# A change to a kernel

A Trainium2 kernel in Tile. Each change is traced through the code before it is run; then its result is given, and at the end why.

## The inputs

From the reference program:

~~~python
D_MODEL = 1024
BATCH = 1
SEQ = 1024
DEPTH = 1
CHUNK = 64
N_PREV_CHUNKS = 8
BAND_CHUNKS = N_PREV_CHUNKS + 1
N_HEADS = 16
HEAD_DIM = 64
D_ATTN = N_HEADS * HEAD_DIM
D_CONV = D_MODEL
CONV_WIDTH = 3
MAX_REL = 256
D_FF = 4 * D_MODEL
N_BRANCHES = 2
EPS = 1e-6
NEG_INF = -1e30
kernel_name = "chunk_causal_hybrid_attn_shortconv_block"
_drawn_inputs = setup_inputs
def setup_inputs(seed: int = 0) -> dict:
    key = jax.random.key(seed)
    ks = jax.random.split(key, 20)
    f32 = jnp.float32
    d_in = 3 * D_ATTN + 3 * D_CONV
    return {
        "x": jax.random.normal(ks[0], (BATCH, SEQ, D_MODEL), f32),
        "norm1_g": 1.0 + 0.05 * jax.random.normal(ks[1], (D_MODEL,), f32),
        "w_in": jax.random.normal(ks[2], (D_MODEL, d_in), f32) * D_MODEL ** -0.5,
        "q_norm_g": 1.0 + 0.05 * jax.random.normal(ks[3], (HEAD_DIM,), f32),
        "k_norm_g": 1.0 + 0.05 * jax.random.normal(ks[4], (HEAD_DIM,), f32),
        "rel_bias": 0.5 * jax.random.normal(ks[5], (N_HEADS, 2 * MAX_REL + 1), f32),
        "conv_w": jax.random.normal(ks[6], (CONV_WIDTH, D_CONV), f32) * CONV_WIDTH ** -0.5,
        "conv_b": 0.02 * jax.random.normal(ks[7], (D_CONV,), f32),
        "w_attn_proj": jax.random.normal(ks[8], (D_ATTN, D_MODEL), f32) * D_ATTN ** -0.5,
        "w_conv_proj": jax.random.normal(ks[9], (D_CONV, D_MODEL), f32) * D_CONV ** -0.5,
        "w_gate": jax.random.normal(ks[10], (D_MODEL, N_BRANCHES * D_MODEL), f32) * D_MODEL ** -0.5,
        "b_gate": 0.02 * jax.random.normal(ks[11], (N_BRANCHES * D_MODEL,), f32),
        "w_out": jax.random.normal(ks[12], (D_MODEL, D_MODEL), f32) * D_MODEL ** -0.5,
        "norm2_g": 1.0 + 0.05 * jax.random.normal(ks[13], (D_MODEL,), f32),
        "w_up": jax.random.normal(ks[14], (D_MODEL, D_FF), f32) * D_MODEL ** -0.5,
        "w_down": jax.random.normal(ks[15], (D_FF, D_MODEL), f32) * D_FF ** -0.5,
    }
def setup_inputs(seed=0):
    import zlib
    import numpy as np
    out = dict(_drawn_inputs(seed))
    spreads = {}
    factors = {'q_norm_g': 8.0, 'k_norm_g': 8.0, 'conv_b': 5.523, 'b_gate': 8.0}
    for name, (base, spread) in spreads.items():
        noise = np.random.default_rng([zlib.crc32(name.encode()), seed]).standard_normal(out[name].shape)
        drawn = base * np.exp(spread * noise) if base else spread * noise
        out[name] = __import__('jax').numpy.asarray(drawn.astype(out[name].dtype))
    for name, factor in factors.items():
        out[name] = (out[name] * factor).astype(out[name].dtype)
    return out
~~~

## The kernel

This version passes the check below. Parts that the changes do not touch are left out, as marked.

~~~python
from contextlib import ExitStack
import concourse.bass as bass
import concourse.tile as tile
from concourse import mybir
from concourse._compat import with_exitstack
from concourse.masks import make_identity
F32 = mybir.dt.float32
F32R = mybir.dt.float32r
AF = mybir.ActivationFunctionType
ALU = mybir.AluOpType
AX = mybir.AxisListType
PSUM = bass.MemoryType.PSUM
DRAM = bass.MemoryType.DRAM
P = 128
S = 1024
D = 1024
NH = 16
DH = 64
FF = 4096
NT = S // P
ND = D // P
HC = 512
EPS = 1e-6
NEG = -1e30
C_BG = 0
C_CW = 16
C_CB = 40
C_GQ = 48
C_GK = 49
C_G1 = 50
C_G2 = 58
NSV = 66
@with_exitstack
def block_kernel(ctx, tc, x, xt, wqkv, wcnv, wgate, wcp, wap, wout, wup, wdown,
# ... lines 35 to 43 stand in the diff
    make_identity(nc, ident)
    ones = const.tile([P, P], F32, name="ones")
    nc.gpsimd.memset(ones[:], 1.0)
    nhalf = const.tile([P, 4], F32, name="nhalf")
    nc.gpsimd.memset(nhalf[:], -0.5)
    gq8 = const.tile([P, 1], F32, name="gq8")
    nc.vector.tensor_scalar(gq8[:], sv[:, C_GQ:C_GQ + 1], DH ** -0.5, None, op0=ALU.mult)
    last = [None]
    def pin(ins):
        if last[0] is not None:
# ... lines 54 to 61 stand in the diff
        return (nc.scalar.copy(hi, src),
                nc.vector.tensor_tensor(lo, src, hi.bitcast(F32), op=ALU.subtract))
    def gate(ins):
        tc.add_manual_dep(ins.ins, last[0].ins.name, mybir.DependencyInfo(
            mybir.DependencyClass.NoSync, mybir.DependencyReason.DATA), reason="order")
        return ins
    def fetch_w(src, shape, name, pool=None):
        raw = (pool or wp[0]).tile([P] + shape, F32, name=f"r_{name}", tag="raw",
                                   bufs=2 if pool else wp[2])
        nc.sync.dma_start(raw[:], src)
        return raw
    def split_w(raw, name, gated=False):
        w = wp[0].tile([P, 2] + list(raw.shape[1:]), F32R, name=f"w_{name}", tag="w", bufs=wp[1])
        ins = split(w[:, 0], w[:, 1], raw[:])
        if gated:
            for i in ins:
                gate(i)
        return w
    def load_w(src, shape, name):
        return split_w(fetch_w(src, shape, name), name)
    def load_t(src, name):
        return [load_w(src[u], [4, P], f"{name}_{u}") for u in range(2)]
    def rstd(y, t, v):
        nc.gpsimd.tensor_tensor(y, v, nhalf[:, :v.shape[1]], op=ALU.pow)
# ... lines 86 to 92 stand in the diff
        return pool.tile([P, HC], F32, name=name, tag=tag)
    def t_stages(src, mov, evac, name, order=None):
        st = {}
        def load():
            st["w"] = load_t(src, name)
        def mm(c, kt):
# ... lines 99 to 123 stand in the diff
    attp = ExitStack()
# ... lines 125 to 134 stand in the diff
        for i in range(parts):
            nc.sync.dma_start(xg[:, i * n:(i + 1) * n], xt[st, :, i * n:(i + 1) * n])
        return xg
    def row_cut(xg, st, parts=1, gated=False):
        so = (st % 4) * P
        h = hT[st // 4]
        n = ND // parts
        for i in range(parts):
            k = slice(i * n, (i + 1) * n)
            g = sv[:, C_G1 + i * n:C_G1 + (i + 1) * n].unsqueeze(2).to_broadcast([P, n, P])
            ins = (nc.vector.tensor_tensor(xg[:, k], xg[:, k], g, op=ALU.mult),)
            ins += split(h[:, 0, k, so:so + P], h[:, 1, k, so:so + P], xg[:, k])
# ... lines 147 to 149 left out
    def row_scale(pool, sts):
        n, a = len(sts), sts[0]
        w = pool.tile([P, 4, 4], F32, name=f"rw{a}", tag="rw")
        ss, v, y, t = (w[:, i, :n] for i in range(4))
        for st in sts:
            xn = pool.tile([P, D], F32, name=f"xn{st}", tag="xn")
            nc.sync.dma_start(xn[:], x[st * P:(st + 1) * P, :])
            nc.scalar.activation(xn[:], xn[:], AF.Square, accum_out=w[:, 0, st - a:st - a + 1])
        nc.gpsimd.tensor_scalar(v, ss, 1.0 / D, EPS, op0=ALU.mult, op1=ALU.add)
        nc.gpsimd.tensor_scalar(rr[:, 1, a:a + n], v, EPS, None, op0=ALU.mult)
        rstd(y, t, v)
        nc.gpsimd.tensor_scalar(t, t, -0.5, 1.5, op0=ALU.mult, op1=ALU.add)
        nc.gpsimd.tensor_tensor(rr[:, 0, a:a + n], y, t, op=ALU.mult)
    PA = [slice(0, DH), slice(DH, P)]
    class Pair:
        pass
    def qkv_stages(p):
        c = Pair()
        c.qq, c.k2, c.qn = [None] * 2, [None] * 2, [None] * 2
        c.raw, c.ws = [None] * 4, [None] * 4
        def fetch(u, pool=None):
            c.raw[u] = fetch_w(wqkv[p, u], [2, 384], f"q{p}_{u}", pool)
        def cut(u, gated=True):
            c.ws[u] = split_w(c.raw[u], f"q{p}_{u}", gated)
        def mm(st, dt):
            hf, s4 = st // 4, st % 4
            def go():
                if st == 0 and dt == 0:
                    c.vt = a1.tile([P, NT, 2, 2, DH], F32R, name=f"vt{p}", tag="vt")
                if s4 == 0 and dt == 0:
                    c.qn[hf] = a1.tile([P, 4, 2, P], F32, name=f"qn{p}_{hf}", tag="qn")
                if dt == 0:
                    c.ps = bank(f"psq{p}_{st}")
                def mms(kt, ps, first, end):
                    for i, j in ps:
                        matmul(c.ps[:, :384], hT[hf][:, i, kt, s4 * P:(s4 + 1) * P],
                               c.ws[kt // 2][:, j, kt % 2, :], first and (i, j) == (0, 0),
                               end and (i, j) == (1, 0))
                if p == 0 and st == 0:
                    mms(dt, ((0, 0), (0, 1)), dt == 0, False)
                    if dt == ND - 1:
                        for kt in range(ND):
                            mms(kt, ((1, 0),), False, kt == ND - 1)
                else:
                    mms(dt, ((0, 0), (0, 1), (1, 0)), dt == 0, dt == ND - 1)
                if dt == ND - 1:
                    evac(st, c.ps)
            return go
        def evac(st, ps):
            hf, s4 = st // 4, st % 4
            qk = ps[:, 0:256].rearrange("p (a b) -> p a b", a=4)
            sq = a1.tile([P, 4, DH], F32, name=f"sq{p}_{st}", tag="sq")
            w = a1.tile([P, 4, 4], F32, name=f"qw{p}_{st}", tag="qw")
            ss, v, y, t = (w[:, i, :] for i in range(4))
            nc.scalar.square(sq[:], qk)
            nc.vector.tensor_reduce(ss, sq[:], axis=AX.X, op=ALU.add)
# ... lines 206 to 222 left out
        def tr_q(hf):
            def go():
                tq = pst.tile([P, HC], F32, name=f"tq{p}_{hf}", tag="tp")
                for s4 in range(4):
                    transpose(tq[:, s4 * P:(s4 + 1) * P], c.qn[hf][:, s4, 0, :])
                hl = a1.tile([P, 2, HC], F32R, name=f"qh{p}_{hf}", tag="qh", bufs=1)
                nc.scalar.activation(hl[:, 0], tq[:], AF.Copy, scale=gq8[:])
                nc.vector.scalar_tensor_tensor(hl[:, 1], tq[:], gq8[:], hl[:, 0].bitcast(F32),
                                               op0=ALU.mult, op1=ALU.subtract)
                c.qq[hf] = [a1.tile([P, 2, HC], F32R, name=f"q{t}{p}_{hf}", tag=f"q{t}")
                            for t in range(2)]
                for t in range(2):
                    for h in range(2):
                        for o in range(2):
                            nc.sync.dma_start(c.qq[hf][t][PA[o], h, :].bitcast(F32),
                                              hl[PA[h], t].bitcast(F32))
            return go
        def tr_k(hf):
            def go():
                tk = pst.tile([P, HC], F32, name=f"tk{p}_{hf}", tag="tp")
                for s4 in range(4):
                    transpose(tk[:, s4 * P:(s4 + 1) * P], c.qn[hf][:, s4, 1, :])
                kh = a1.tile([P, 2, HC], F32R, name=f"kh{p}_{hf}", tag="kh", bufs=1)
                gk = sv[:, C_GK:C_GK + 1]
                nc.scalar.activation(kh[:, 0], tk[:], AF.Copy, scale=gk)
                nc.vector.scalar_tensor_tensor(kh[:, 1], tk[:], gk, kh[:, 0].bitcast(F32),
                                               op0=ALU.mult, op1=ALU.subtract)
                k2 = c.k2[hf] = a1.tile([P, 2, HC], F32R, name=f"k2{p}_{hf}", tag="k2", bufs=3)
                for h in range(2):
                    for t in range(2):
                        nc.sync.dma_start(k2[PA[t], h, :].bitcast(F32), kh[PA[h], t].bitcast(F32))
            return go
        tiles = [[mm(st, dt) for dt in range(ND)] for st in range(NT)]
        return c, fetch, cut, tiles, [[tr_q(hf), tr_k(hf)] for hf in range(2)]
# ... lines 257 to 262 left out
        bt = biast[p, h] = a2.tile([P, 5 * P], F32, name=f"b{p}_{h}", tag="bias")
# ... lines 264 to 266 left out
    def unit_stages(p, c, m, h):
        lo = slice(h * DH, h * DH + DH)
        pr = {}
        def scores(b):
# ... lines 271 to 274 left out
            def go():
                sc = pss.tile([P, 2 * HC], F32, name=f"s{p}_{h}_{i}", tag="s")
                for f in range(2):
                    a, e = max(k0, f * HC), min(k1, (f + 1) * HC)
                    if a < e:
                        o = f * HC
# ... lines 281 to 283 left out
                pt = a2.tile([P, 5 * P], F32, name=f"p{p}_{h}_{i}", tag="pr", bufs=4)
                sm = a2.tile([P, 3], F32, name=f"sm{p}_{h}_{i}", tag="sm", bufs=4)
                pw = pt[:, :w]
                nc.vector.tensor_tensor_reduce(pw, sc[:, k0:k1], biast[p, h][:, 5 * P - w:], -1.0,
                                               3e38, ALU.add, ALU.min, sm[:, 0:1])
                nc.scalar.activation(pw, pw, AF.Exp, bias=sm[:, 0:1], scale=-1.0,
                                     accum_out=sm[:, 1:2])
                nc.vector.reciprocal(sm[:, 2:3], sm[:, 1:2])
                nc.vector.tensor_scalar(pw, pw, sm[:, 2:3], None, op0=ALU.mult)
                pr[b] = (pt, k0)
                if i == NT - 1:
                    load_bias(p + 1, h)
            return go
        j0 = max(0, 2 * m - 4)
        items = [(j, (0, 1)) for j in range(max(0, 2 * m - 3), 2 * m + 1)]
        if 2 * m - 4 >= 0:
            items.append((2 * m - 4, (0,)))
        items.append((2 * m + 1, (1,)))
        groups, n = [[]], 0
        for it in items:
            if n + len(it[1]) > 4:
                groups.append([])
                n = 0
            groups[-1].append(it)
            n += len(it[1])
        st = {"n": 0}
        def tr(g):
            def go():
                tp = pst.tile([P, HC], F32, name=f"tp{p}_{h}_{m}_{g}", tag="tp")
                n = 0
                for j, bs in groups[g]:
                    for b in bs:
                        src, k0 = pr[b]
                        transpose(tp[:, n * P:(n + 1) * P], src[:, j * P - k0:(j + 1) * P - k0])
                        n += 1
                pt = st[g] = a2.tile([P, 2, HC], F32R, name=f"pt{p}_{h}_{m}_{g}", tag="pt", bufs=3)
                split(pt[:, 0, :n * P], pt[:, 1, :n * P], tp[:, :n * P])
            return go
        def pv(g):
            def go():
                if g == 0:
                    st["av"] = psv.tile([P, 2 * P], F32, name=f"av{p}_{h}_{m}", tag="av")
# ... lines 326 to 331 left out
                               st["n"] == 0, st["n"] == 2 * len(items) - 1)
                        st["n"] += 1
                    n += len(bs)
                if g == len(groups) - 1:
                    if m % 2 == 0 and h == 0:
                        c.ao = a2.tile([P, 4 * P], F32, name=f"ao{p}_{m}", tag="ao")
                    tm = a2.tile([DH, 2 * P], F32, name=f"tm{p}_{h}_{m}", tag="tm", bufs=1)
                    nc.scalar.copy(tm[:], av[DH:P, :])
# ... lines 340 to 346 stand in the diff
        vs = [pv(g) for g in range(k)] + [skip] * (3 - k)
        return [scores(0), scores(1)], ts, vs
    now = [0]
    due = {}
    def later(n, f):
        due.setdefault(now[0] + n, []).append(f)
    def step():
# ... lines 354 to 356 left out
    def weave(main, fill):
        done = 0
        for n, f in enumerate(main):
# ... lines 360 to 365 left out
    def plan_weights(fetch, cut):
        for n, u, f in ((18, 0, fetch), (18, 1, fetch), (24, 0, cut), (32, 1, cut),
                        (38, 2, fetch), (38, 3, fetch), (60, 2, cut), (62, 3, cut)):
            later(n, lambda f=f, u=u: f(u))
    QN, VN = [7], [7]
    pairs = [qkv_stages(p) for p in range(NH // 2)]
    cur, fetch, cut, tiles, trs = pairs[0]
    with tc.tile_pool(name="ln1", bufs=2) as ln1:
        xs = {0: row_load(ln1, 0, 2)}
        for u in range(4):
            fetch(u, ln1 if u < 2 else None)
# ... lines 377 to 385 left out
        plan_weights(*pairs[1][1:3])
        banks = [(psmm, "mm")] * 2 + [(pst, "tp")] * 3 + [(psmm, "mm")] * 2 + [(psv, "av")]
        for st in range(NT):
            for n, f in enumerate(tiles[st]):
                f()
                if n == 0:
                    if st + 4 < NT:
                        xs[st + 4] = row_load(ln1, st + 4)
                    if st in (1, 3, 5):
                        row_scale(ln1, list(range(st + 2, min(st + 4, NT))))
                if n == 1 and st + 2 < NT:
# ... lines 397 to 403 left out
        banks = [(psmm, "mm")] * 2
    dg = [None]
    def diag(st):
        def go():
            if st == 0:
                dg[0] = a1.tile([P, NT, P], F32, name="dg", tag="qh", bufs=1)
            gate(nc.vector.tensor_scalar(dg[0][:, st, :], ident[:], rr[:, 0, st:st + 1], None,
                                         op0=ALU.mult))
        return go
    def spread_rows(c):
        def go():
            ps = pst.tile([P, HC], F32, name=f"rb{c}", tag="tp")
            for s4 in range(4):
                matmul(ps[:, s4 * P:(s4 + 1) * P], ones[:], dg[0][:, 4 * c + s4, :], True, True)
            nc.scalar.copy(rb[:, c * HC:(c + 1) * HC], ps[:])
        return go
    att2 = ExitStack()
# ... lines 421 to 432 stand in the diff
    NG = 5
    for p in range(NH // 2):
        nxt = None
        if p + 1 < NH // 2:
            nxt, fetch, cut, tiles, ntrs = pairs[p + 1]
            if p + 2 < NH // 2:
                plan_weights(*pairs[p + 2][1:3])
            fl = sum(tiles, [])
            fill = (fl[:10] + trs[1][:1] + fl[10:14] + trs[1][1:] + fl[14:42] + ntrs[0][:1]
                    + fl[42:46] + ntrs[0][1:] + fl[46:])
            if p == 0:
                for st in range(NT):
# ... lines 445 to 447 left out
        else:
            gs = sum([gate_stages(t) for t in range(NG)], [])
# ... lines 450 to 452 left out
        for m in range(4):
            for h in range(2):
                u = unit_stages(p, cur, m, h)
                if prev is not None:
                    t, v = prev[1], prev[2]
                    main += [u[0][0], t[0], t[1], u[0][1], t[2], v[0], v[1], v[2]]
                else:
                    main += [u[0][0], skip, skip, u[0][1]] + [skip] * 4
                prev = u
        if nxt is None:
            t, v = prev[1], prev[2]
            main += [t[0], t[1], v[0], t[2], v[1], v[2]]
        weave(main, fill)
# ... lines 466 to 612 stand in the diff
    c = np.ascontiguousarray
# ... lines 614 to 624 stand in the diff
    sv = np.concatenate([
        g["b_gate"].reshape(16, P).T,
        g["conv_w"].reshape(24, P).T,
        g["conv_b"].reshape(8, P).T,
        np.tile(g["q_norm_g"], 2)[:, None],
        np.tile(g["k_norm_g"], 2)[:, None],
# ... lines 631 to 639 stand in the diff
    import concourse.bacc as _bacc
    from concourse.bass_utils import run_bass_kernel_spmd as _run
    nc = _bacc.Bacc("TRN2", target_bir_lowering=False, num_devices=1)
    arrays, args = {}, []
    for name, a in _layout(inputs).items():
        arrays[f"in_{name}_dram"] = a
        args.append(nc.dram_tensor(f"in_{name}_dram", a.shape, mybir.dt.from_np(a.dtype),
                                   kind="ExternalInput").ap())
    args.append(nc.dram_tensor("out_0_dram", (D, S), F32, kind="ExternalOutput").ap())
# ... lines 649 to 651 left out
    import numpy as np
    return np.ascontiguousarray(r.results[0]["out_0_dram"].T)[None]
~~~

## The check

Each version is built for the chip and then run in the instruction-level simulator with its race detector on. The run must end, and the outputs must be finite and agree with the reference within bounds. A version can fail by a data race, a semaphore race, a deadlock, NaN or inf, wrong values, a read of memory that it has not written, or a refusal by the build. The simulator fills memory that was never written with NaN and refuses most reads of bytes that still belong to an earlier tile. Tile gives a tile its slot at its first write; tiles of one tag take their slots in the order in which the code first writes them, while other ready work may be reordered; a deadlock over slots is found when the kernel is built.

## Change 1, to the kernel above

~~~diff
--- before.py
+++ after.py
@@ -35,9 +35,7 @@
                  biasw, svec, out):
     nc = tc.nc
     const = ctx.enter_context(tc.tile_pool(name="const", bufs=1))
-    apool = ctx.enter_context(tc.tile_pool(name="apool", bufs=2))
     dram = ctx.enter_context(tc.tile_pool(name="dram", bufs=1, space=DRAM))
-    psmm = ctx.enter_context(tc.tile_pool(name="psmm", bufs=2, space=PSUM))
     sv = const.tile([P, NSV], F32, name="sv")
     nc.scalar.dma_start(sv[:], svec)
     ident = const.tile([P, P], F32, name="ident")
@@ -54,8 +52,8 @@
             tc.add_manual_dep(ins.ins, last[0].ins.name, mybir.DependencyInfo(
                 mybir.DependencyClass.NoSync, mybir.DependencyReason.DATA), reason="order")
         last[0] = ins
-    def matmul(ps, lhsT, rhs, start, stop):
-        pin(nc.tensor.matmul(ps, lhsT, rhs, start=start, stop=stop))
+    def matmul(ps, lhsT, rhs, start, stop, chain=False):
+        pin(nc.tensor.matmul(ps, lhsT, rhs, start=start, stop=stop, skip_group_check=chain))
     def transpose(o, i):
         pin(nc.tensor.transpose(o, i, ident[:]))
     def split(hi, lo, src):
@@ -86,7 +84,6 @@
         nc.gpsimd.tensor_tensor(t, y, y, op=ALU.mult)
         nc.gpsimd.tensor_tensor(t, t, v, op=ALU.mult)
     turn = [0]
-    banks = [(psmm, "mm")] * 2
     def bank(name):
         pool, tag = banks[turn[0] % len(banks)]
         turn[0] += 1
@@ -99,25 +96,22 @@
             def go():
                 if kt == 0:
                     st[c] = bank(f"ps_{name}_{c}")
-                w = st["w"][kt // 4]
+                w = st["w"][kt % 2]
                 for n, (i, j) in enumerate(((0, 0), (1, 0), (0, 1))):
-                    matmul(st[c][:], w[:, i, kt % 4, :], mov[c][:, j, kt, :],
+                    matmul(st[c][:], w[:, i, kt // 2, :], mov[c][:, j, kt, :],
                            kt == 0 and n == 0, kt == ND - 1 and n == 2)
                 if kt == ND - 1:
                     evac(c, st[c])
             return go
         return load, [[mm(c, kt) for kt in range(ND)] for c in range(2)]
-    def t_layout(*a):
-        load, halves = t_stages(*a)
-        load()
-        for h in halves:
-            for f in h:
-                f()
-    def new_act(name):
-        return [apool.tile([P, 2, ND, HC], F32R, name=f"{name}{c}", tag="act") for c in range(2)]
-    hT = new_act("hT")
+    hpool = ExitStack()
+    apool = hpool.enter_context(tc.tile_pool(name="apool", bufs=2))
+    hT = [apool.tile([P, 2, ND, HC], F32R, name=f"hT{c}", tag="act") for c in range(2)]
     rr = const.tile([P, 2, NT], F32, name="rr")
     rb = const.tile([P, S], F32, name="rb")
+    psm = ExitStack()
+    psmm = psm.enter_context(tc.tile_pool(name="psmm", bufs=2, space=PSUM))
+    banks = [(psmm, "mm")] * 2
     att = ExitStack()
     a1 = att.enter_context(tc.tile_pool(name="a1", bufs=2))
     wp = (a1, 6, 2)
@@ -125,10 +119,14 @@
     pst = attp.enter_context(tc.tile_pool(name="pst", bufs=3, space=PSUM))
     pss = attp.enter_context(tc.tile_pool(name="pss", bufs=1, space=PSUM))
     psv = attp.enter_context(tc.tile_pool(name="psv", bufs=1, space=PSUM))
-    aoD = [[dram.tile([P, HC], F32, name=f"aoD{p}_{c}") for c in range(2)]
-           for p in range(NH // 2)]
+    aoD = [dram.tile([P, S], F32, name=f"aoD{p}") for p in range(NH // 2)]
     gD = [dram.tile([P, S], F32, name=f"gD{t}") for t in range(16)]
     mcD = [dram.tile([P, S], F32, name=f"mcD{t}") for t in range(ND)]
+    yD = [dram.tile([P, S], F32, name=f"yD{t}") for t in range(ND)]
+    mD = [dram.tile([P, S], F32, name=f"mD{t}") for t in range(ND)]
+    x2D = [dram.tile([P, S], F32, name=f"x2D{t}") for t in range(ND)]
+    h2D = [dram.tile([P, S], F32, name=f"h2D{t}") for t in range(ND)]
+    uD = [dram.tile([P, S], F32, name=f"uD{t}") for t in range(FF // P)]
     def row_load(pool, st, parts=1):
         xg = pool.tile([P, ND, P], F32, name=f"xt{st}", tag="xt", bufs=4)
         n = ND // parts
@@ -340,7 +338,7 @@
                     nc.vector.tensor_tensor(c.ao[lo, (m % 2) * 2 * P:(m % 2 + 1) * 2 * P],
                                             av[0:DH, :], tm[:], op=ALU.add)
                     if m % 2 and h:
-                        nc.sync.dma_start(aoD[p][m // 2][:], c.ao[:])
+                        nc.sync.dma_start(aoD[p][:, (m // 2) * HC:(m // 2 + 1) * HC], c.ao[:])
             return go
         k = len(groups)
         ts = [tr(g) for g in range(k)] + [skip] * (3 - k)
@@ -421,12 +419,13 @@
     a2 = att2.enter_context(tc.tile_pool(name="a2", bufs=2, side="right"))
     for h in range(2):
         load_bias(0, h)
+    gp = (a1, "sq", 2)
     def gate_stages(t):
         def ev(c, ps):
-            g = a1.tile([P, HC], F32, name=f"gp{t}_{c}", tag="sq")
+            g = gp[0].tile([P, HC], F32, name=f"gp{t}_{c}", tag=gp[1], bufs=gp[2])
             nc.vector.tensor_tensor(g[:], ps[:], rb[:, c * HC:(c + 1) * HC], op=ALU.mult)
             nc.sync.dma_start(gD[t][:, c * HC:(c + 1) * HC], g[:])
-        load, halves = t_stages(wgate[t], hT, ev, f"g{t}")
+        load, halves = t_stages(wgate[t // 2, 2 * (t % 2):2 * (t % 2) + 2], hT, ev, f"g{t}")
         halves[0][0] = (lambda f: lambda: (load(), f()))(halves[0][0])
         return halves[0] + halves[1]
     prev = None
@@ -466,147 +465,343 @@
         cur, trs = nxt, ntrs
     att2.close()
     attp.close()
-    wpool = ctx.enter_context(tc.tile_pool(name="wpool", bufs=2, side="right"))
-    psx = ctx.enter_context(tc.tile_pool(name="psx", bufs=6, space=PSUM))
-    banks = [(psx, "x")] * 3 + [(psmm, "mm")] + [(psx, "x")] * 3 + [(psmm, "mm")]
-    for t in range(NG, 16):
-        if t == NG + 2:
-            wp = (wpool, 7, 2)
-        for f in gate_stages(t):
-            f()
     att.close()
-    acc = [[None] * 2 for _ in range(ND)]
-    with tc.tile_pool(name="bpool", bufs=2) as bpool:
-        yc = [bpool.tile([P, 2, ND, HC], F32R, name=f"yc{c}", tag="b") for c in range(2)]
-        with tc.tile_pool(name="cv", bufs=1) as cv:
-            rb2 = cv.tile([P, S], F32, name="rb2")
-            nc.vector.tensor_tensor(rb2[:], rb[:], rb[:], op=ALU.mult)
-            for t in range(ND):
-                cs = cv.tile([P, S], F32, name=f"cs{t}", tag="cs")
-                u = cv.tile([P, S + 2], F32, name=f"u{t}", tag="u")
-                y = cv.tile([P, S], F32, name=f"y{t}", tag="y")
-                def ev_c(c, ps):
-                    cc = slice(c * HC, (c + 1) * HC)
-                    nc.vector.tensor_tensor(cs[:, cc], ps[:], rb2[:, cc], op=ALU.mult)
-                def ev_x(c, ps):
-                    nc.vector.tensor_tensor(u[:, 2 + c * HC:2 + (c + 1) * HC], ps[:],
-                                            cs[:, c * HC:(c + 1) * HC], op=ALU.mult)
-                def ev_b(c, ps):
-                    yy = y[:, c * HC:(c + 1) * HC]
-                    nc.vector.tensor_tensor(yy, ps[:], yy, op=ALU.mult)
-                    split(yc[c][:, 0, t, :], yc[c][:, 1, t, :], yy)
-                t_layout(wcnv[1, t], hT, ev_c, f"c{t}")
-                nc.gpsimd.memset(u[:, 0:2], 0.0)
-                t_layout(wcnv[2, t], hT, ev_x, f"x{t}")
-                cw = [sv[:, C_CW + 8 * j + t:C_CW + 8 * j + t + 1] for j in range(3)]
-                nc.vector.tensor_scalar(y[:], u[:, 2:], cw[2], sv[:, C_CB + t:C_CB + t + 1],
-                                        op0=ALU.mult, op1=ALU.add)
-                for j in (1, 0):
-                    nc.vector.scalar_tensor_tensor(y[:], u[:, j:j + S], cw[j], y[:],
-                                                   op0=ALU.mult, op1=ALU.add)
-                nc.vector.tensor_tensor(y[:], y[:], rb[:], op=ALU.mult)
-                t_layout(wcnv[0, t], hT, ev_b, f"b{t}")
-        aoT = new_act("aoT")
-        with tc.tile_pool(name="mg", bufs=2) as mg:
-            for p in range(NH // 2):
-                for c in range(2):
-                    a = mg.tile([P, HC], F32, name=f"a{p}_{c}", tag="a")
-                    nc.sync.dma_start(a[:], aoD[p][c][:])
-                    split(aoT[c][:, 0, p, :], aoT[c][:, 1, p, :], a[:])
-            def gate_of(t, c):
-                g = mg.tile([P, HC], F32, name=f"gl{t}_{c}", tag="gl")
-                nc.sync.dma_start(g[:], gD[t][:, c * HC:(c + 1) * HC])
-                nc.scalar.activation(g[:], g[:], AF.Sigmoid, bias=sv[:, C_BG + t:C_BG + t + 1])
-                return g
-            for t in range(ND):
-                def ev(c, ps, t=t):
-                    g = gate_of(ND + t, c)
-                    nc.vector.tensor_tensor(g[:], ps[:], g[:], op=ALU.mult)
-                    nc.sync.dma_start(mcD[t][:, c * HC:(c + 1) * HC], g[:])
-                t_layout(wcp[t], yc, ev, f"cp{t}")
-            mT = [bpool.tile([P, 2, ND, HC], F32R, name=f"mT{c}", tag="b") for c in range(2)]
-            for t in range(ND):
-                def ev(c, ps, t=t):
-                    g = gate_of(t, c)
-                    mc = mg.tile([P, HC], F32, name=f"mc{t}_{c}", tag="mc")
-                    nc.sync.dma_start(mc[:], mcD[t][:, c * HC:(c + 1) * HC])
-                    nc.vector.tensor_tensor(g[:], ps[:], g[:], op=ALU.mult)
-                    nc.vector.tensor_tensor(g[:], g[:], mc[:], op=ALU.add)
-                    split(mT[c][:, 0, t, :], mT[c][:, 1, t, :], g[:])
-                t_layout(wap[t], aoT, ev, f"ap{t}")
-        h2T = new_act("h2T")
-        apl = ctx.enter_context(tc.tile_pool(name="apl", bufs=1, side="right"))
-        rb2 = rb
-        ssq = [apl.tile([P, HC], F32, name=f"ssq{c}") for c in range(2)]
-        for t in range(ND):
-            def ev(c, ps, t=t):
-                a = acc[t][c] = apl.tile([P, HC], F32, name=f"acc{t}_{c}")
+    psm.close()
+    ps8 = ctx.enter_context(tc.tile_pool(name="ps8", bufs=8, space=PSUM))
+    js = [ctx.enter_context(tc.tile_pool(name="jsa", bufs=2, side="right")), None]
+    wk = ctx.enter_context(tc.tile_pool(name="wk", bufs=1, side="right"))
+    banks = [(ps8, "x")]
+    wp = (wk, 5, 6)
+    class Work:
+        def __init__(self, name, e, stg, tt, side="right"):
+            self.stack, self.n = ExitStack(), (e, stg, tt)
+            self.pool = self.stack.enter_context(tc.tile_pool(name=name, bufs=1, side=side))
+        def e(self, name):
+            return self.pool.tile([P, HC], F32, name=name, tag="e", bufs=self.n[0])
+        def stg(self, name):
+            return self.pool.tile([P, S], F32, name=name, tag="stg", bufs=self.n[1])
+        def tt(self, name):
+            return self.pool.tile([P, HC], F32, name=name, tag="tt", bufs=self.n[2])
+    bw = Work("bwa", 5, 4, 4)
+    PROD = {1: ("a11", 0), 2: ("a12", 1), 3: ("s4", 2), 4: ("a22", 6), 5: ("s1", 3),
+            6: ("s2", 4), 7: ("s3", 5)}
+    ORDER = (1, 2, 6, 7, 5, 4, 3)
+    def etile(name):
+        return bw.e(name)
+    def slot(j, name, fetch):
+        b = []
+        for r in range(2):
+            src = bw.stg(f"b{name}{j}_{r}")
+            fetch(src[:], 2 * j + r)
+            b.append([src[:, cols(c)] for c in range(2)])
+        o = js[j // 2].tile([P, 7, 2, HC], F32R, name=f"o{name}{j}", tag="js")
+        def put(i, x):
+            split(o[:, i, 0, :], o[:, i, 1, :], x)
+        def minus(i, x, y):
+            t = bw.tt(f"t{name}{j}_{i}")
+            nc.gpsimd.tensor_tensor(t[:], x, y, op=ALU.subtract)
+            put(i, t[:])
+            return t[:]
+        put(0, b[0][0])
+        t1 = minus(3, b[0][1], b[0][0])
+        put(1, b[1][0])
+        t2 = minus(4, b[1][1], t1)
+        put(2, b[1][1])
+        minus(5, b[1][1], b[0][1])
+        minus(6, b[1][0], t2)
+        return o
+    def from_dram(tiles, first=0):
+        return lambda dst, kt: nc.sync.dma_start(dst, tiles[first + kt][:])
+    def cols(c):
+        return slice(c * HC, (c + 1) * HC)
+    def weights(src, name):
+        a = {}
+        for n, k in enumerate(("a11", "a12", "a21", "a22")):
+            a[k] = fetch_w(src[n], [4, P], f"{name}_{k}")
+        for k, x, y, op in (("s1", "a21", "a22", ALU.add), ("s2", "s1", "a11", ALU.subtract),
+                            ("s3", "a11", "a21", ALU.subtract), ("s4", "a12", "s2", ALU.subtract)):
+            a[k] = wk.tile([P, 4, P], F32, name=f"{name}_{k}", tag="ss", bufs=3)
+            nc.gpsimd.tensor_tensor(a[k][:], a[x][:], a[y][:], op=op)
+        return {i: split_w(a[PROD[i][0]], f"{name}_{i}") for i in ORDER}
+    def mms(ps, w, o, i, j, start, stop, chain):
+        x = o[j]
+        for n, (u, v) in enumerate(((0, 0), (1, 0), (0, 1))):
+            matmul(ps[:], w[i][:, u, j, :], x[:, PROD[i][1], v, :], start and n == 0,
+                   stop and n == 2, chain)
+    def snap(ps, name):
+        e = etile(name)
+        nc.scalar.copy(e[:], ps[:])
+        return e
+    def product(src, o, name, ev, wide=False, between=None):
+        w = weights(src, name)
+        if not wide:
+            a = bank(f"pa_{name}")
+            def whole(ps, i, start, stop):
+                for j in range(4):
+                    mms(ps, w, o, i, j, start and j == 0, stop and j == 3, True)
+            whole(a, 1, True, True)
+            if ev.sums:
+                ev.add(0, 0, a, True, False)
+            else:
+                s1 = snap(a, f"s1_{name}")
+            c = bank(f"pc_{name}")
+            whole(c, 2, True, True)
+            if ev.sums:
+                ev.add(0, 0, c, False, True)
+            else:
+                ev.put(0, 0, c, s1)
+            whole(a, 6, False, True)
+            if ev.sums:
+                ev.add(1, 0, a, True, False)
+            else:
+                u2 = snap(a, f"u2_{name}")
+            b = bank(f"pb_{name}")
+            whole(b, 7, True, True)
+            if ev.sums:
+                ev.add(1, 1, b, True, False)
+            else:
+                s7 = snap(b, f"s7_{name}")
+            whole(a, 5, False, True)
+            if ev.sums:
+                ev.add(1, 1, a, False, True)
+            else:
+                ev.put(1, 1, a, s7)
+            whole(b, 4, False, True)
+            if ev.sums:
+                ev.add(1, 0, b, False, True)
+            else:
+                ev.put(1, 0, b, u2)
+            whole(a, 3, False, True)
+            if ev.sums:
+                ev.add(0, 1, a, True, True)
+            else:
+                ev.put(0, 1, a, None)
+            return
+        ps = {}
+        for j in range(4):
+            for i in ORDER:
+                if j == 0:
+                    ps[i] = bank(f"p{i}_{name}")
+                mms(ps[i], w, o, i, j, j == 0, j == 3, False)
+            if between:
+                between(j)
+        s1 = snap(ps[1], f"s1_{name}")
+        if ev.sums:
+            ev.add(0, 0, ps[2], True, False)
+            ev.add(0, 0, s1, False, True)
+        else:
+            ev.put(0, 0, ps[2], s1)
+        u2, u4 = etile(f"u2_{name}"), etile(f"u4_{name}")
+        nc.vector.tensor_tensor(u2[:], ps[6][:], s1[:], op=ALU.add)
+        nc.vector.tensor_tensor(u4[:], ps[5][:], u2[:], op=ALU.add)
+        nc.vector.tensor_tensor(u2[:], ps[7][:], u2[:], op=ALU.add)
+        for (r, cc), p, e in (((0, 1), 3, u4), ((1, 0), 4, u2)):
+            if ev.sums:
+                ev.add(r, cc, ps[p], True, False)
+                ev.add(r, cc, e, False, True)
+            else:
+                ev.put(r, cc, ps[p], e)
+        if ev.sums:
+            ev.add(1, 1, ps[7], True, False)
+            ev.add(1, 1, u4, False, True)
+        else:
+            ev.put(1, 1, ps[7], u4)
+    class Put:
+        sums = False
+        def __init__(self, put):
+            self.put = put
+    class Add:
+        sums = True
+        def __init__(self, add):
+            self.add = add
+    def value(out, ps, e):
+        if e is None:
+            nc.scalar.copy(out, ps[:])
+        else:
+            nc.vector.tensor_tensor(out, ps[:], e[:], op=ALU.add)
+    def phase(jobs, o, nxt):
+        made = [None] * 4
+        def build(j):
+            if nxt:
+                made[j] = nxt(j)
+        for n, (src, name, ev) in enumerate(jobs):
+            first, end = n == 0, n == len(jobs) - 1
+            product(src, o, name, ev, first or end, build if end else None)
+        return made
+    def fetch_h(d, kt):
+        nc.sync.dma_start(d.rearrange("p (s q) -> p s q", s=NT),
+                          xt[:, :, kt, :].rearrange("s p q -> p s q"))
+        nc.vector.scalar_tensor_tensor(d, d, sv[:, C_G1 + kt:C_G1 + kt + 1], rb[:],
+                                       op0=ALU.mult, op1=ALU.mult)
+    ho = [None] * 4
+    for j in range(2):
+        ho[j] = slot(j, "h", fetch_h)
+    gp = (bw.pool, "e", bw.n[0])
+    for f in gate_stages(NG):
+        f()
+    hpool.close()
+    js[1] = ctx.enter_context(tc.tile_pool(name="jsb", bufs=2))
+    for j in range(2, 4):
+        ho[j] = slot(j, "h", fetch_h)
+    def gate_job(i):
+        def put(r, c, ps, e):
+            g = etile(f"gp{i}_{r}{c}")
+            value(g[:], ps, e)
+            nc.sync.dma_start(gD[2 * i + r][:, cols(c)], g[:])
+        return wgate[i], f"g{i}", Put(put)
+    cvs = ExitStack()
+    cv = cvs.enter_context(tc.tile_pool(name="cv", bufs=1))
+    def conv_jobs(i):
+        st = {}
+        def put_c(r, c, ps, e):
+            if "u" not in st:
+                st["u"] = cv.tile([P, 2, S + 2], F32, name=f"u{i}", tag="u")
+                nc.gpsimd.memset(st["u"][:, :, 0:2], 0.0)
+            value(st["u"][:, r, 2 + c * HC:2 + (c + 1) * HC], ps, e)
+        def put_x(r, c, ps, e):
+            u = st["u"][:, r, 2 + c * HC:2 + (c + 1) * HC]
+            if e is None:
+                nc.vector.tensor_tensor(u, ps[:], u, op=ALU.mult)
+            else:
+                nc.vector.tensor_tensor(e[:], ps[:], e[:], op=ALU.add)
+                nc.gpsimd.tensor_tensor(u, e[:], u, op=ALU.mult)
+            st["n"] = st.get("n", 0) + 1
+            if st["n"] == 4:
+                y = st["y"] = cv.tile([P, 2, S], F32, name=f"y{i}", tag="y")
+                for q in range(2):
+                    t = 2 * i + q
+                    cw = [sv[:, C_CW + 8 * n + t:C_CW + 8 * n + t + 1] for n in range(3)]
+                    nc.scalar.activation(y[:, q], st["u"][:, q, 2:], AF.Identity, scale=cw[2],
+                                         bias=sv[:, C_CB + t:C_CB + t + 1])
+                    for n in (1, 0):
+                        nc.vector.scalar_tensor_tensor(y[:, q], st["u"][:, q, n:n + S], cw[n],
+                                                       y[:, q], op0=ALU.mult, op1=ALU.add)
+        def put_b(r, c, ps, e):
+            y = st["y"][:, r, cols(c)]
+            if e is None:
+                nc.vector.tensor_tensor(y, ps[:], y, op=ALU.mult)
+            else:
+                nc.vector.tensor_tensor(e[:], ps[:], e[:], op=ALU.add)
+                nc.gpsimd.tensor_tensor(y, e[:], y, op=ALU.mult)
+            nc.sync.dma_start(yD[2 * i + r][:, cols(c)], y)
+        return [(wcnv[k, i], f"{n}{i}", Put(f))
+                for k, n, f in ((1, "c", put_c), (2, "x", put_x), (0, "b", put_b))]
+    jobs = [gate_job(3)] + sum([conv_jobs(i) for i in range(4)], [])
+    jobs += [gate_job(i) for i in range(4, 8)]
+    yo = phase(jobs, ho, lambda j: slot(j, "y", from_dram(yD)))
+    cvs.close()
+    bw.stack.close()
+    bw = Work("bwb", 6, 3, 4)
+    xws = ExitStack()
+    xw = xws.enter_context(tc.tile_pool(name="xw", bufs=1))
+    def gate_of(t, c):
+        g = xw.tile([P, HC], F32, name=f"gl{t}_{c}", tag="gl", bufs=4)
+        nc.sync.dma_start(g[:], gD[t][:, cols(c)])
+        nc.scalar.activation(g[:], g[:], AF.Sigmoid, bias=sv[:, C_BG + t:C_BG + t + 1])
+        return g
+    def cp_job(i):
+        def put(r, c, ps, e):
+            t = 2 * i + r
+            g = gate_of(ND + t, c)
+            if e is None:
+                nc.vector.tensor_tensor(g[:], ps[:], g[:], op=ALU.mult)
+            else:
+                nc.vector.tensor_tensor(e[:], ps[:], e[:], op=ALU.add)
+                nc.gpsimd.tensor_tensor(g[:], e[:], g[:], op=ALU.mult)
+            nc.sync.dma_start(mcD[t][:, cols(c)], g[:])
+        return wcp[i], f"cp{i}", Put(put)
+    ao = phase([cp_job(i) for i in range(4)], yo, lambda j: slot(j, "a", from_dram(aoD)))
+    def ap_job(i):
+        def put(r, c, ps, e):
+            t = 2 * i + r
+            g = gate_of(t, c)
+            mc = xw.tile([P, HC], F32, name=f"mc{t}_{c}", tag="mc", bufs=2)
+            nc.sync.dma_start(mc[:], mcD[t][:, cols(c)])
+            if e is None:
+                nc.vector.tensor_tensor(g[:], ps[:], g[:], op=ALU.mult)
+            else:
+                nc.vector.tensor_tensor(e[:], ps[:], e[:], op=ALU.add)
+                nc.vector.tensor_tensor(g[:], e[:], g[:], op=ALU.mult)
+            nc.vector.tensor_tensor(g[:], g[:], mc[:], op=ALU.add)
+            nc.sync.dma_start(mD[t][:, cols(c)], g[:])
+        return wap[i], f"ap{i}", Put(put)
+    mo = phase([ap_job(i) for i in range(4)], ao, lambda j: slot(j, "m", from_dram(mD)))
+    ssq = xw.tile([P, S], F32, name="ssq")
+    sp = xw.tile([P, S], F32, name="sp")
+    nc.vector.tensor_scalar(sp[:], rb[:], 1.0, None, op0=ALU.add)
+    nc.vector.reciprocal(sp[:], sp[:])
+    nc.vector.tensor_tensor(sp[:], sp[:], rb[:], op=ALU.mult)
+    def out_job(i):
+        blocks = {}
+        def block(r, c):
+            if (r, c) not in blocks:
+                t = 2 * i + r
+                a = blocks[r, c] = xw.tile([P, HC], F32, name=f"x{t}_{c}", tag="gl", bufs=4)
                 nc.sync.dma_start(a.rearrange("p (s q) -> p s q", s=4),
-                                    xt[4 * c:4 * c + 4, :, t, :].rearrange("s p q -> p s q"))
-                nc.vector.tensor_tensor(a[:], ps[:], a[:], op=ALU.add)
-                g2 = sv[:, C_G2 + t:C_G2 + t + 1]
-                hi = h2T[c][:, 0, t, :]
-                nc.scalar.activation(hi, a[:], AF.Copy, scale=g2)
-                nc.vector.scalar_tensor_tensor(h2T[c][:, 1, t, :], a[:], g2, hi.bitcast(F32),
-                                               op0=ALU.mult, op1=ALU.subtract)
+                                  xt[4 * c:4 * c + 4, :, t, :].rearrange("s p q -> p s q"))
+            return blocks[r, c]
+        def add(r, c, x, first, end):
+            t, a = 2 * i + r, block(r, c)
+            nc.vector.tensor_tensor(a[:], x[:], a[:], op=ALU.add)
+            if end:
+                nc.sync.dma_start(x2D[t][:, cols(c)], a[:])
+                h = etile(f"h{t}_{c}")
+                nc.vector.scalar_tensor_tensor(h[:], a[:], sv[:, C_G2 + t:C_G2 + t + 1],
+                                               sp[:, cols(c)], op0=ALU.mult, op1=ALU.mult)
+                nc.sync.dma_start(h2D[t][:, cols(c)], h[:])
                 if t == 0:
-                    nc.scalar.square(ssq[c][:], a[:])
+                    nc.scalar.square(ssq[:, cols(c)], a[:])
                 else:
-                    sq = apl.tile([P, HC], F32, name=f"sq{t}_{c}", tag="sq2")
+                    sq = xw.tile([P, HC], F32, name=f"sq{t}_{c}", tag="mc", bufs=2)
                     nc.scalar.square(sq[:], a[:])
-                    nc.vector.tensor_tensor(ssq[c][:], ssq[c][:], sq[:], op=ALU.add)
-            t_layout(wout[t], mT, ev, f"o{t}")
-    def mean_square(c):
+                    nc.gpsimd.tensor_tensor(ssq[:, cols(c)], ssq[:, cols(c)], sq[:], op=ALU.add)
+        return wout[i], f"o{i}", Add(add)
+    h2o = phase([out_job(i) for i in range(4)], mo, lambda j: slot(j, "n", from_dram(h2D)))
+    def up_job(i):
+        def put(r, c, ps, e):
+            t = 2 * i + r
+            if e is None:
+                e = etile(f"ur{t}_{c}")
+                nc.scalar.copy(e[:], ps[:])
+            else:
+                nc.vector.tensor_tensor(e[:], ps[:], e[:], op=ALU.add)
+            nc.vector.scalar_tensor_tensor(e[:], e[:], 0.0, e[:], op0=ALU.max, op1=ALU.mult)
+            nc.sync.dma_start(uD[t][:, cols(c)], e[:])
+        return wup[i], f"u{i}", Put(put)
+    uo = phase([up_job(i) for i in range(16)], h2o, lambda j: slot(j, "u0", from_dram(uD)))
+    ms = rb
+    for c in range(2):
         ps = bank(f"ss2_{c}")
-        cc = slice(c * HC, (c + 1) * HC)
-        matmul(ps[:], ones[:], ssq[c][:], True, True)
-        nc.vector.tensor_scalar(rb2[:, cc], ps[:], 1.0 / D, EPS, op0=ALU.mult, op1=ALU.add)
-        nc.vector.reciprocal(rb2[:, cc], rb2[:, cc])
-    with tc.tile_pool(name="mlp", bufs=2) as mlp:
-        NK = FF // 256
-        def up(k):
-            ut = mlp.tile([P, 2, 2, S], F32R, name=f"ut{k}", tag="ut")
-            def ev(f):
-                def go(c, ps):
-                    q = mlp.tile([P, HC], F32, name=f"rq{k}_{f}_{c}", tag="rq")
-                    cc = slice(c * HC, (c + 1) * HC)
-                    nc.vector.scalar_tensor_tensor(q[:], ps[:], 0.0, rb2[:, cc],
-                                                   op0=ALU.max, op1=ALU.mult)
-                    nc.vector.tensor_tensor(q[:], ps[:], q[:], op=ALU.mult)
-                    split(ut[:, 0, f, cc], ut[:, 1, f, cc], q[:])
-                return go
-            s = [t_stages(wup[2 * k + f], h2T, ev(f), f"u{k}_{f}") for f in range(2)]
-            for f in range(2):
-                s[f][0]()
-            for c in range(2):
-                for f in range(2):
-                    for n, g in enumerate(s[f][1][c]):
-                        g()
-                        if k == 0 and c == 0 and n == 3:
-                            mean_square(f)
-            return ut
-        def down(k, ut):
-            wd = [[load_w(wdown[2 * k + f, n], [4, P], f"d{k}_{f}_{n}") for f in range(2)]
-                  for n in range(2)]
-            for t in range(ND):
-                for c in range(2):
-                    ps = bank(f"pd{k}_{t}_{c}")
-                    cc = slice(c * HC, (c + 1) * HC)
-                    m = 0
-                    for f in range(2):
-                        for i, j in ((0, 0), (1, 0), (0, 1)):
-                            matmul(ps[:], wd[t // 4][f][:, i, t % 4, :], ut[:, j, f, cc],
-                                   m == 0, m == 5)
-                            m += 1
-                    a = acc[t][c]
-                    nc.vector.tensor_tensor(a[:], ps[:], a[:], op=ALU.add)
-                    if k == NK - 1:
-                        nc.sync.dma_start(out[t * P:(t + 1) * P, cc], a[:])
-        ut = up(0)
-        for k in range(NK):
-            nxt = up(k + 1) if k + 1 < NK else None
-            down(k, ut)
-            ut = nxt
+        matmul(ps[:], ones[:], ssq[:, cols(c)], True, True)
+        m = ms[:, cols(c)]
+        nc.vector.tensor_scalar(m, ps[:], 1.0 / D, EPS, op0=ALU.mult, op1=ALU.add)
+        for _ in range(2):
+            nc.vector.tensor_tensor(m, m, sp[:, cols(c)], op=ALU.mult)
+        nc.vector.reciprocal(m, m)
+    xws.close()
+    bw.stack.close()
+    bw = Work("bwc", 3, 2, 2)
+    accp = ctx.enter_context(tc.tile_pool(name="accp", bufs=1))
+    acc = [accp.tile([P, S], F32, name=f"acc{t}") for t in range(ND)]
+    def down_job(k, i):
+        def add(r, c, x, first, end):
+            t = 2 * i + r
+            a = acc[t][:, cols(c)]
+            if k == 0 and first:
+                nc.scalar.copy(a, x[:])
+            else:
+                nc.vector.tensor_tensor(a, x[:], a, op=ALU.add)
+            if k == 3 and end:
+                x2 = etile(f"xr{t}_{c}")
+                nc.sync.dma_start(x2[:], x2D[t][:, cols(c)])
+                nc.vector.tensor_tensor(a, a, ms[:, cols(c)], op=ALU.mult)
+                nc.vector.tensor_tensor(a, a, x2[:], op=ALU.add)
+                nc.sync.dma_start(out[t * P:(t + 1) * P, cols(c)], a)
+        return wdown[k, i], f"d{k}_{i}", Add(add)
+    for k in range(4):
+        nxt = (lambda j, k=k: slot(j, f"u{k + 1}", from_dram(uD, 8 * k + 8))) if k < 3 else None
+        uo = phase([down_job(k, i) for i in range(4)], uo, nxt)
+    bw.stack.close()
 def _layout(inputs):
     import numpy as np
     g = {k: np.asarray(v) for k, v in inputs.items()}
@@ -614,11 +809,11 @@
     w_in = g["w_in"]
     w = w_in[:, :3072].reshape(4, 2, P, 3, 8, P).transpose(4, 0, 2, 1, 3, 5)
     wqkv = c(w).reshape(8, 4, P, 2, 384)
-    def units(a):
-        n = a.shape[1] // P
-        return c(a.reshape(2, 4, P, n, P).transpose(3, 0, 2, 1, 4))
-    wcnv = np.stack([units(w_in[:, 3072 + 1024 * i:4096 + 1024 * i]) for i in range(3)])
-    wdown = c(g["w_down"].reshape(32, P, 2, 4, P).transpose(0, 2, 1, 3, 4))
+    def pairs(a):
+        n = a.shape[1] // 256
+        return c(a.reshape(4, 2, P, n, 2, P).transpose(3, 4, 1, 2, 0, 5)).reshape(n, 4, P, 4, P)
+    wcnv = np.stack([pairs(w_in[:, 3072 + 1024 * i:4096 + 1024 * i]) for i in range(3)])
+    wdown = np.stack([pairs(g["w_down"][1024 * i:1024 * i + 1024]) for i in range(4)])
     xt = c(g["x"][0].reshape(8, P, 8, P).transpose(0, 3, 2, 1))
     idx = np.clip(np.arange(P)[:, None] - np.arange(5 * P)[None, :] + 512, -256, 256) + 256
     biasw = c(g["rel_bias"][:, idx])
@@ -631,9 +826,9 @@
         g["norm1_g"].reshape(8, P).T,
         g["norm2_g"].reshape(8, P).T], axis=1)
     return {
-        "x": c(g["x"][0]), "xt": xt, "wqkv": wqkv, "wcnv": c(wcnv), "wgate": units(g["w_gate"]),
-        "wcp": units(g["w_conv_proj"]), "wap": units(g["w_attn_proj"]),
-        "wout": units(g["w_out"]), "wup": units(g["w_up"]), "wdown": wdown,
+        "x": c(g["x"][0]), "xt": xt, "wqkv": wqkv, "wcnv": c(wcnv), "wgate": pairs(g["w_gate"]),
+        "wcp": pairs(g["w_conv_proj"]), "wap": pairs(g["w_attn_proj"]),
+        "wout": pairs(g["w_out"]), "wup": pairs(g["w_up"]), "wdown": c(wdown),
         "biasw": biasw, "svec": c(sv),
     }
 def kernel(**inputs):
~~~

### Trace

1. Hunks in diff order.
 - `apool` and `psmm` leave the context stack. `hpool` (tag "act", two tiles) and `psm` ("mm", 2 banks) replace them, each closable.
 - `matmul` gains `chain`, passed on as `skip_group_check`.
 - `t_stages` indexes weights by `kt % 2` and `kt // 2`; `t_layout` and `new_act` go.
 - `aoD` becomes one [P, S] tile per pair; `yD`, `mD`, `x2D`, `h2D`, `uD` are new DRAM tiles.
 - `gp` selects the gate tile's pool and tag; `wgate` is indexed by pair and half.
 - The tail is rewritten: `ps8` (8 banks), `jsa`/`jsb` (tag "js", 2 each), `wk` (tags "w", "raw", "ss"), `Work` pools ("e", "stg", "tt"), a seven-product block scheme, and phases gate/conv, cp, ap, out, up, down.
 - `_layout` replaces `units` with `pairs`.

2. Weight layout. `pairs` reshapes to (kj 4, kr 2, P, n, mr 2, P) and transposes to (n, mr, kr, P, kj, P). Flattened, index 2*mr+kr gives a11, a12, a21, a22, with kj on the free axis. Contraction block kt = 2*kj+kr. In `t_stages`, `st["w"][kt % 2]` picks kr and `kt // 2` picks kj, and `wgate[t // 2, 2 * (t % 2):...]` picks mr. For t=5 this is pair 2, rows 2 and 3. The indices agree.

3. Algebra. `slot` stores B11, B21, B22, T1=B12-B11, T2=B22-T1, T3=B22-B12 and B21-T2 at indices 0..6. `PROD` pairs a11·B11, a12·B21, s4·B22, a22·(B21-T2), s1·T1, s2·T2, s3·T3, with s1=a21+a22, s2=s1-a11, s3=a11-a21, s4=a12-s2. C11=P1+P2, U2=P1+P6, C22=U2+P5+P7, C21=U2+P7+P4, C12=U2+P5+P3. The narrow path: bank a goes P1, U2, U2+P5, then +P3; bank b goes P7, then P7+P4; s7 and u2 complete the other two blocks. The wide path forms the same sums. The algebra holds.

4. PSUM. Before the tail, `pst` 3, `pss` 2, `psv` 1 and `psmm` 2 make 8 banks. `attp.close()` and `psm.close()` precede `ps8` with 8. A wide product takes 7. In a narrow product bank a is read between groups while later matmuls use `start=False`; the PSUM page allows a synchronised read in the middle of an accumulation, and bits set by P1 make P6 add. Each bank holds one tile, so no other group's first matmul clears those bits.

5. Weight slots. `wp = (wk, 5, 6)`, and `split_w` allocates `tag="w", bufs=wp[1]`, so "w" has 5 slots; `fetch_w` uses `wp[2]`=6 for "raw". `weights` ends in `return {i: split_w(...) for i in ORDER}`, with `ORDER = (1, 2, 6, 7, 5, 4, 3)`: seven "w" tiles per product. Do seven tiles fit through 5 slots?

6. Narrow product by hand. Tiles w1, w2, w6, w7, w5 take the five slots. `whole(a, 1, ...)` runs all four j on w1, its last use, so w1's slot goes to w4. `whole(c, 2, ...)` frees w2's slot for w3. The matmuls needing w4 and w3 come later in PE order. "ss" has 3 slots for four tiles: s1, s2, s3 fill them; s4 can take s3's slot after `split_w` of product 7, or s1's after product 5. Both precede product 3. The narrow form moves on.

7. Wide product by hand. `phase` passes `first or end` as `wide`, so the first job, `gate_job(3)`, is wide. The loop is `for j in range(4): for i in ORDER: ... mms(ps[i], w, o, i, j, j == 0, j == 3, False)`.
 - j=0: matmuls on w1, w2, w6, w7, w5 at column 0, then on w4, then w3.
 - j=1, 2: the same seven in the same order.
 - j=3: w1's last reader is the (j=3, i=1) matmul.
 So all seven tiles are live from j=0 to j=3.

8. Where does w4 get a slot? At its first write all five slots belong to w1, w2, w6, w7, w5. The earliest release is w1's, after (j=3, i=1). The matmul (j=0, i=4) needs w4. `matmul` goes through `pin`, which adds a dependency on `last[0]`, so every TensorE instruction stays in code order, and (j=3, i=1) stands behind (j=0, i=4). Hence: w4's write waits for the release of w1, w1's release waits for (j=3, i=1), that waits for (j=0, i=4), and that waits for w4. The cycle closes.

9. Can older tiles lend slots? Tiles of `gate_stages(NG)` also use "w" in `wk`; they are older and only add pressure, then release. `wp` is not reassigned in the tail after `(wk, 5, 6)`. A reordering of ready work does not help, because no other instruction frees a "w" slot. The cycle exists on every schedule.

10. Remaining places. `between(j)` sits inside the j loop, before any `ev.put`. For `mo`, the last job is `ap_job(3)`, which writes `mD[6]` and `mD[7]` in its puts. `build(3)` calls `slot(3, "m", from_dram(mD))`, which reads `mD[6]` and `mD[7]` earlier in the code. Nothing wrote those DRAM bytes. `h2D[6]` and `h2D[7]` after `out_job(3)` show the same pattern. For `yD` the last job is `gate_job(7)` and all conv writes are earlier; `aoD` is complete; `uD[0..7]` are written by the first four of 16 up jobs. So two handovers read too early, a second fault, in later phases.

11. New slot of "js" during a last product. The y0 write waits for `ho[0]`, whose last readers are the j=0 matmuls, already ahead in PE order; that handover alone does not close a cycle. "e" tiles: the tightest pool, `bwc` with 3, holds s1, u2, u4 in a wide product; `xr` tiles release after one add, and s1 releases after `u2`'s first sum. This closes.

12. Operands. GpSimd computes only on SBUF tiles (`stg`, `tt`, raw weights, `ss` and `e` among them), and `put_x`, `put_b` read PSUM on VectorE first, so the PSUM rule for GpSimd is kept. The `sp` factor is rr/(1+rr) under rb; the `rr` lines it rests on are partly left out, and the verdict does not depend on them. The SBUF total cannot be formed with the left-out lines.

13. Weighing. The "w" cycle is met at the first job of the first phase, is certain, and a deadlock over slots is found at build. The early read of `mD[6]` comes many jobs later and would need the schedule to get that far; only a check made while tracing would put it ahead. The forecast is that the build stops on a slot deadlock: five "w" slots for seven tiles that the wide product holds at once.

Verdict before the run: it deadlocks (chance of passing: 3 in 100).

### Result

The version deadlocked.

~~~text
DeadlockException: Deadlock detected!
Tile u1_7873 (needed by I-7874, InstMemset from kernel.py::659) is waiting for a slot of tag 'u' of pool 'cv' (bufs=1); all of that tag's slots are held by u0_7452.
Tile r_x0_a12_7525 (needed by I-7526, InstDMACopy from kernel.py::69) is waiting for a slot of tag 'raw' of pool 'wk' (bufs=6); all of that tag's slots are held by r_c0_a11_7387, r_c0_a12_7389, r_c0_a21_7391, r_c0_a22_7393, r_g3_a22_7246, r_x0_a11_7523.
Tile w_g3_4_7271 (needed by I-7272, InstTensorCopy from kernel.py::60) is waiting for a slot of tag 'w' of pool 'wk' (bufs=5); all of that tag's slots are held by w_g3_1_7256, w_g3_2_7259, w_g3_5_7268, w_g3_6_7262, w_g3_7_7265.
Tile c0_s3_7399 (needed by I-7400, InstTensorTensor from kernel.py::524) is waiting for a slot of tag 'ss' of pool 'wk' (bufs=3); all of that tag's slots are held by c0_s1_7395, c0_s2_7397, g3_s4_7254.
If the tiles on a line above must be live at the same time, raise bufs= for their tag or give some of them another tag.
  line 844, in kernel: with tile.TileContext(nc) as tc:
~~~

## Trying a fix

Steps 7 and 8 found this cycle: `w_g3_4` waits while `w_g3_1`, `_2`, `_6`, `_7` and `_5` fill all 5 slots; the other lines queue behind it. Step 10's early `mD`/`h2D` reads are mended too, as are puts that overwrite `s1` and `u4` before their later reads.

~~~diff
--- before.py
+++ after.py
@@ -579,11 +579,12 @@
             return
         ps = {}
-        for j in range(4):
-            for i in ORDER:
-                if j == 0:
-                    ps[i] = bank(f"p{i}_{name}")
-                mms(ps[i], w, o, i, j, j == 0, j == 3, False)
-            if between:
-                between(j)
+        for wave in (ORDER[:4], ORDER[4:]):
+            for j in range(4):
+                for i in wave:
+                    if j == 0:
+                        ps[i] = bank(f"p{i}_{name}")
+                    mms(ps[i], w, o, i, j, j == 0, j == 3, False)
+                if between and wave[-1] == ORDER[-1] and j < 3:
+                    between(j)
         s1 = snap(ps[1], f"s1_{name}")
         if ev.sums:
@@ -591,5 +592,5 @@
             ev.add(0, 0, s1, False, True)
         else:
-            ev.put(0, 0, ps[2], s1)
+            ev.put(0, 0, ps[2], snap(s1, f"e2_{name}"))
         u2, u4 = etile(f"u2_{name}"), etile(f"u4_{name}")
         nc.vector.tensor_tensor(u2[:], ps[6][:], s1[:], op=ALU.add)
@@ -601,5 +602,5 @@
                 ev.add(r, cc, e, False, True)
             else:
-                ev.put(r, cc, ps[p], e)
+                ev.put(r, cc, ps[p], snap(e, f"e{p}_{name}"))
         if ev.sums:
             ev.add(1, 1, ps[7], True, False)
@@ -607,4 +608,6 @@
         else:
             ev.put(1, 1, ps[7], u4)
+        if between:
+            between(3)
     class Put:
         sums = False
~~~

The waves hold four and three weight tiles, so `w4` and `w3` wait only for finished first-wave matmuls. Five "w" slots then suffice without new SBUF, which the printed pools nearly exhaust. Building slot 3 after the evacuation orders its DRAM reads, and the copies keep `s1` and `u4` intact. They lengthen the queue for "e", but each release precedes the next need. Seven PSUM banks remain enough. Left-out lines and untested later phases are the remaining risk. Chance of passing: 80 in 100.

The patched version passed the check.

The run confirms that the patched version builds and gives right values (it was not run on a chip). The waves cure the slot cycle; the snap copies and the later `between(3)` were not tested alone. Given up: operand slots are released only in the second wave, and slot 3 is built after the puts even in handovers that did not need it. Seven "w" slots, with space taken from other tags, are another place to mend.

## Why change 1 failed

The rule follows from the code and the message: tiles that matmuls in a fixed order need together must all have slots, since `pin` lets no later reader run first to free one. Before the change, each `t_layout` call read just two "w" tiles, against 7 slots in the tail.

On a chip. The build stops while the instructions are being ordered, so no program exists and nothing reaches a chip.

The trace in hindsight. Steps 5 to 9 decided it. Step 3 is false where it says that the wide path forms the same sums. The puts of `cp_job`, `ap_job` and `up_job` add into `e` in place, so in a wide product `ev.put(0, 0, ps[2], s1)` overwrites `s1` before `u2` is summed from it, and the (0, 1) put overwrites `u4` before `ev.put(1, 1, ps[7], u4)` reads it. The first and last jobs of those phases would give wrong values (not run on their own); the patched version hands the puts copies made by `snap`. Step 10's second fault stands in the code, and the first result does not reach it. In the patched version slots 0 to 2, whose tiles 0 to 5 earlier jobs wrote, are still built inside the loop, and `between(3)` follows the last put. Step 12 left the `rr` lines and the SBUF total open; the patch adds no pool space, and the patched version's pass shows that both are in order for the check.

To carry over. When a loop over products is turned inside out, so that the contraction step is outermost, count the weight tiles read in every pass against their tag's slots, with the matmuls held in code order. Check as well that any prefetch placed inside that loop reads only what earlier code has written, and that a callback which writes into its argument is not handed a value still to be read.
